# A change to a kernel

A Trainium2 kernel in raw Bass. Each change is traced through the code before it is run; then its result is given, and at the end why.

## The inputs

From the reference program:

~~~python
D_MODEL = 1024
BATCH = 1
SEQ = 2048
DEPTH = 1
DEC_BATCH = 8
DEC_SEQ = 8
PAST_LEN = 2048
PAGE_SIZE = 128
CONV_DIM = 1024
CONV_WIDTH = 3
N_HEADS = 8
N_KV_HEADS = 2
HEAD_DIM = 128
ATT_DIM = N_HEADS * HEAD_DIM
N_IDX_HEADS = 8
IDX_DIM = 64
TOPK_MAX = 256
Q_BLOCK = 128
EPS = 1e-6
NEG_INF = -1e30
kernel_name = "gated_conv_dsa_parallel_hybrid_step"
_drawn_inputs = setup_inputs
def setup_inputs(seed: int = 0) -> dict:
    key = jax.random.key(seed)
    ks = jax.random.split(key, 24)
    f32 = jnp.float32
    n_pages = PAST_LEN // PAGE_SIZE
    n_used = DEC_BATCH * n_pages
    n_phys = n_used + max(1, n_used // 4)
    p_cols = int(sum(_proj_sizes()))
    page_table = jax.random.permutation(ks[0], n_phys)[:n_used].reshape(DEC_BATCH, n_pages).astype(jnp.int32)
    nrm = lambda k, shape, s: jax.random.normal(k, shape, f32) * s
    return {
        "x_prompt": nrm(ks[1], (BATCH, SEQ, D_MODEL), 1.0),
        "x_sample": nrm(ks[2], (DEC_BATCH, DEC_SEQ, D_MODEL), 1.0),
        "c_prompt": nrm(ks[3], (BATCH, D_MODEL), 1.0),
        "c_sample": nrm(ks[4], (DEC_BATCH, D_MODEL), 1.0),
        "cache_k": nrm(ks[5], (DEPTH, n_phys, PAGE_SIZE, N_KV_HEADS, HEAD_DIM), 1.0),
        "cache_v": nrm(ks[6], (DEPTH, n_phys, PAGE_SIZE, N_KV_HEADS, HEAD_DIM), 1.0),
        "cache_kidx": nrm(ks[7], (DEPTH, n_phys, PAGE_SIZE, IDX_DIM), 1.0),
        "state_conv": nrm(ks[8], (DEPTH, DEC_BATCH, CONV_WIDTH - 1, CONV_DIM), 1.0),
        "page_table": page_table,
        "norm_g": 1.0 + nrm(ks[9], (DEPTH, D_MODEL), 0.05),
        "w_mod": nrm(ks[10], (DEPTH, D_MODEL, 3 * D_MODEL), 0.5 * D_MODEL ** -0.5),
        "b_mod": nrm(ks[11], (DEPTH, 3 * D_MODEL), 0.02),
        "w_in": nrm(ks[12], (DEPTH, D_MODEL, p_cols), D_MODEL ** -0.5),
        "conv_w": nrm(ks[13], (DEPTH, CONV_WIDTH, CONV_DIM), CONV_WIDTH ** -0.5),
        "q_norm": 1.0 + nrm(ks[14], (DEPTH, HEAD_DIM), 0.05),
        "k_norm": 1.0 + nrm(ks[15], (DEPTH, HEAD_DIM), 0.05),
        "w_proj_a": nrm(ks[16], (DEPTH, CONV_DIM, D_MODEL), CONV_DIM ** -0.5),
        "w_proj_b": nrm(ks[17], (DEPTH, ATT_DIM, D_MODEL), ATT_DIM ** -0.5),
        "w_out": nrm(ks[18], (DEPTH, D_MODEL, D_MODEL), D_MODEL ** -0.5),
    }
def setup_inputs(seed=0):
    import zlib
    import numpy as np
    out = dict(_drawn_inputs(seed))
    spreads = {}
    factors = {'cache_k': 6.474, 'cache_v': 5.188, 'cache_kidx': 5.534, 'q_norm': 8.0}
    for name, (base, spread) in spreads.items():
        noise = np.random.default_rng([zlib.crc32(name.encode()), seed]).standard_normal(out[name].shape)
        drawn = base * np.exp(spread * noise) if base else spread * noise
        out[name] = __import__('jax').numpy.asarray(drawn.astype(out[name].dtype))
    for name, factor in factors.items():
        out[name] = (out[name] * factor).astype(out[name].dtype)
    return out
~~~

## The kernel

This version passes the check below. Parts that the changes do not touch are left out, as marked.

~~~python
from contextlib import ExitStack
import numpy as np
import concourse.bass as bass
from concourse import mybir
F32, F32R = mybir.dt.float32, mybir.dt.float32r
BF16, F16 = mybir.dt.bfloat16, mybir.dt.float16
U32, I32 = mybir.dt.uint32, mybir.dt.int32
ALU = mybir.AluOpType
ACT = mybir.ActivationFunctionType
AX_X = mybir.AxisListType.X
P = 128
D = 1024
SEQ = 2048
NSEQ, NNEW = 8, 8
# ... lines 15 to 19 left out
HEADS, KV, HD = 8, 2, 128
IH, ID = 8, 64
# ... lines 22 to 24 left out
TILE = 512
TILES = SEQ // TILE
BLOCKS = TILE // P
KC = D // P
NS = NSEQ * NNEW
# ... lines 30 to 32 left out
SIZES = [("uh", 1024), ("ub", 1024), ("uc", 1024), ("za", 1024), ("q", 1024), ("k", 256), ("v", 256),
         ("qi", 512), ("ki", 64), ("wi", 8), ("zb", 1024), ("ga", 1024), ("gb", 1024)]
OFFSET = {}
_at = 0
# ... lines 37 to 44 stand in the diff
OUT_B = [("pb", f) for f in range(KC)]
OUT_Y = [("wo", f) for f in range(KC)]
GEMMS = [(t, n, f) for t in range(TILES) for n, f in PROJ_A + PROJ_B + OUT_B + OUT_Y]
WEIGHTS = len(GEMMS) // TILES
def parts(t):
    return ("P", "S") if t == 0 else ("P",)
PRODUCTS = [(j, p) for j, (t, n, f) in enumerate(GEMMS) for p in parts(t)]
PBANK = {jp: i % 4 for i, jp in enumerate(PRODUCTS)}
# ... lines 53 to 55 left out
    def mark(self, *event):
        self.n += self.by
        self.values[event] = self.n
        return self.sem, self.by
    def at(self, *event):
        return self.sem, self.values[event] if self.known else 1
    def end(self):
        return self.sem, max(self.values.values(), default=1)
def program(nc, ins, outs, plan):
    known = bool(plan)
    ctx = ExitStack()
    def signal(name, by=1):
        return Signal(ctx.enter_context(nc.semaphore(name)), plan.setdefault(name, {}), known, by)
    banks = plan.setdefault("banks", {})
    def bank(*key):
        return banks[key] if known else 4
# ... lines 72 to 74 left out
        at = cursor[0]
# ... lines 76 to 78 left out
    def at(name, shape, dt, offset):
        return nc.alloc_sbuf_tensor_at(name, shape, dt, offset=offset)
    def own(name, shape, dt=F32):
        size = int(np.prod(shape[1:])) * (2 if dt in (BF16, F16) else 4)
        return at(name, shape, dt, region(size))
    rKT, rV, rKH, rKL = region(16384), region(16384), region(8192), region(8192)
    rH, rW, rB, rM, rS = region(32768), region(24576), region(32768), region(16384), region(32768)
    KT = at("KT", [P, KV, SEQ], F32, rKT)
    V = at("V", [P, SEQ // P, KV * HD], F32, rV)
    KIH = at("KIH", [P, SEQ], F32R, rKH)
    KIL = at("KIL", [P, SEQ], F32R, rKL)
    HTH = at("HTH", [P, KC, TILE], F32R, rH)
    HTL = at("HTL", [P, KC, TILE], F32R, rH + 16384)
    LP = at("LP", [P, 2, 2, SEQ], F32, rH)
    BBH = at("BBH", [P, KC, TILE], F32R, rH)
    BBL = at("BBL", [P, KC, TILE], F32R, rH + 16384)
# ... lines 95 to 97 left out
    XN = at("XN", [P, BLOCKS, D], F32, rB)
    SQ = [at(f"SQ{i}", [P, TILE], F32, rB + 2048 * i) for i in range(2)]
    RS = [at(f"RS{i}", [P, TILE], F32, rB + 2048 * (2 + i)) for i in range(2)]
# ... lines 101 to 107 stand in the diff
    GB = at("GB", [P, KC, TILE], F32, rB + 16384)
    KLOW = at("KLOW", [P, KV, SEQ], F32R, rKT)
    KHIGH = at("KHIGH", [P, KV, SEQ], F32R, rB + 16384)
    XR = [at(f"XR{i}", [P, BLOCKS, P], F32, rB + 16384 + 2048 * i) for i in range(2)]
    YO = [at(f"YO{i}", [P, BLOCKS, P], F32, rB + 20480 + 2048 * i) for i in range(2)]
    QI = at("QI", [P, IH, TILE], F32R, rM)
    BB = at("BB", [P, HEADS, TILE], F32, rM)
    SC = at("SC", [P, BLOCKS, SEQ], F32, rS)
    MGH = at("MGH", [P, KC, TILE], F32R, rS)
    MGL = at("MGL", [P, KC, TILE], F32R, rS + 16384)
    MW = [at(f"MW{i}", [P, KC, P], F32, rS + 4096 * i) for i in range(8)]
    U = own("U", [P, TILE + 2])
    rT = region(5 * 2048)
    T = [at(f"T{i}", [P, TILE], F32, rT + 2048 * i) for i in range(5)]
# ... lines 122 to 130 left out
    BD = own("BD", [P, TILE], F16)
    ident = own("ident", [P, P])
    ones = own("ones", [P, P])
    COL = own("COL", [P, 58])
# ... lines 135 to 140 stand in the diff
    MROW = [PFX, T[1]]
    def small(a, n):
        return SMALL[:, a:a + n]
    SS, SV, RT, R1, R2 = small(0, 4), small(4, 4), small(8, 4), small(12, 4), small(16, 4)
    EPSC = small(20, 1)
    LO, HI, MID, CNT, NEED, ABS = (small(24 + 6 * i, 5) for i in range(6))
    PM = small(60, 16).rearrange("p (u h c) -> p u h c", u=2, h=2)
# ... lines 148 to 168 left out
    sT = [at(f"sT{i}", [P, NS], F32, rV + 7168 + 256 * i) for i in range(5)]
    sU = at("sU", [P, NSEQ, NNEW + 2], F32, rV + 8448)
    sYT = [at(f"sYT{i}", [P, NS], F32, rV + 8832 + 256 * i) for i in range(2)]
    sKO = at("sKO", [NS, KV * HD], F32, rV + 9344)
    sKIO = at("sKIO", [NS, ID], F32, rV + 10368)
    sQT = at("sQT", [P, NS], F32, rV + 10624)
# ... lines 175 to 178 left out
    sRS = [at(f"sRS{i}", [P, NS], F32, rV + 13696 + 256 * i) for i in range(2)]
    sAS = at("sAS", [P, 8, NS], F32, rV + 14208)
# ... lines 181 to 211 left out
    ps = [ctx.enter_context(nc.psum_tensor(f"ps{i}", [P, TILE], F32)) for i in range(8)]
# ... lines 213 to 217 left out
        signal(n) for n in ("biased", "conv_t", "conv_store", "constants_v", "xs_mod"))
# ... lines 219 to 242 left out
    q_out = [signal(f"q_out{i}", 16) for i in range(2)]
    ma_out = [signal(f"ma_out{i}", 16) for i in range(2)]
    y_out = [signal(f"y_out{i}", 16) for i in range(2)]
    k_out, ki_out, v_out, s_out = (signal(n, 16) for n in ("k_out", "ki_out", "v_out", "s_out"))
# ... lines 247 to 251 left out
    x_t, x_mod, h_high, h_ready = (signal(n) for n in ("x_t", "x_mod", "h_high", "h_ready"))
    w_high, w_split = signal("w_high"), signal("w_split")
    product, evac = signal("product"), signal("evac")
# ... lines 255 to 260 stand in the diff
    u_ready, taps, conv, ba_high, ba_ready, gate_mul = (
        signal(n) for n in ("u_ready", "taps", "conv", "ba_high", "ba_ready", "gate_mul"))
    qk, logits, row_max, expd, diag, p_t, p_copy, p_copy_a, pv, rb, rb_copy, attn, attn_z = (
        signal(n) for n in ("qk", "logits", "row_max", "expd", "diag", "p_t", "p_copy", "p_copy_a", "pv", "rb",
                            "rb_copy", "attn", "attn_z"))
# ... lines 266 to 273 left out
        signal(n) for n in ("s_bx_copy", "s_kt", "s_kt_act", "s_kt_dve", "s_qk", "s_row_max", "s_exp", "s_pt",
                            "s_pt_copy", "s_scaled", "s_pv", "s_turned", "s_attn", "s_attn_z"))
# ... lines 276 to 280 left out
    def width(i):
        return (i + 1) * P
    def pieces(w):
        return [(c, min(TILE, w - c)) for c in range(0, w, TILE)]
# ... lines 285 to 292 left out
    UNITS = [(b, pr) for b in range(BLOCKS) for pr in range(HEADS // 2)]
# ... lines 294 to 300 left out
        before = p_use(t, u, c) - 3
        if before >= 0 and PT_USES[before][0] == t:
            engine.wait_ge(*pv.at(*PT_USES[before]))
    scores = lambda t: SC0 if t == 0 else SC
# ... lines 305 to 311 stand in the diff
    @block.sync
    def _(sp):
        def load_w(j):
            if j >= len(GEMMS):
                return
            if j >= 3:
                sp.wait_ge(*product.at(j - 3, last_part(GEMMS[j - 3][0])))
# ... lines 319 to 348 left out
        for a, n, src in ((0, 8, row("norm_g")), (8, 24, row("b_mod")),
                          (32, 24, ins["conv_w"][0].rearrange("w (k p) -> (w k) p", p=P)),
                          (56, 1, ins["q_norm"]), (57, 1, ins["k_norm"])):
# ... lines 352 to 367 left out
        def store_a(t, i):
            n, f = PROJ_A[i]
            r = slice(t * TILE, (t + 1) * TILE)
            if n == "ki":
                sp.wait_ge(*a_done.at(t, i, "P"))
                sp.dma_start(outs["kidx_prompt"][0, 0, r].rearrange("(b p) d -> p b d", p=P), KIO[:, :, :]
                             ).then_inc(*ki_out.mark(t))
            if n == "k":
                sp.wait_ge(*a_done.at(t, i, "P"))
                sp.dma_start(outs["k_prompt"][0, 0, r, f].rearrange("(b p) d -> p b d", p=P), KO[:, :, :]
                             ).then_inc(*k_out.mark(t, f))
            if n == "v":
                sp.wait_ge(*a_done.at(t, i, "P"))
# ... lines 381 to 387 stand in the diff
                name, src = ("k_sample", sKO) if n == "k" else ("v_sample", sV)
                sp.dma_start(outs[name][0].rearrange("s t h d -> (s t) (h d)"), src[:, :]).then_inc(*s_out.mark(n))
            if t == 0 and n == "ki":
                sp.wait_ge(*a_done.at(t, i, "S"))
                sp.dma_start(outs["kidx_sample"][0].rearrange("s t d -> (s t) d"), sKIO[:, :]).then_inc(*s_out.mark(n))
        def load_q(t, u):
            b, pr = UNITS[u]
            if u >= 2:
                sp.wait_ge(*qk.at(t, u - 2))
            elif u == 0:
# ... lines 398 to 400 left out
                sp.wait_ge(*q_out[0].at(t, 6))
                sp.wait_ge(*q_out[1].at(t, 7))
# ... lines 403 to 412 left out
        for t in range(TILES):
            first = t * (len(GEMMS) // TILES)
            if t == 0:
                store_w(0)
                store_w(1)
            for i in range(len(PROJ_A)):
                load_w(first + i + 3)
                store_w(first + i + 2)
                if i >= 3:
                    store_a(t, i - 3)
            for i in range(len(PROJ_A) - 3, len(PROJ_A)):
                store_a(t, i)
            for i in range(len(PROJ_B)):
                j = first + len(PROJ_A) + i
                if j + 3 not in AFTER_PAGES:
# ... lines 428 to 434 left out
                if n == "pa":
                    sp.wait_ge(*gate_mul.at(t, f, "P"))
                    sp.dma_start(ma_scratch[t, f], T[3 + f % 2][:, :]).then_inc(*ma_out[f % 2].mark(t, f))
                n, f = GEMMS[j - 1][1:]
                if n == "gb":
                    sp.wait_ge(*evac.at(j - 1, "P"))
# ... lines 441 to 494 left out
    def _(act):
# ... lines 496 to 504 left out
        def norm(t):
# ... lines 506 to 513 left out
            for p in parts(t):
                v, r, n = (SV, RT, P) if p == "P" else (NEED[:, 1:2], NEED[:, 2:3], NS)
                act.wait_ge(*var.at(t, p))
                act.activation(r[0:n], v[0:n], ACT.Sqrt).then_inc(*root_x.mark(t, p))
        def modulate(t):
            if t == 0:
                act.wait_ge(*mod_ready.at("AM"))
            for k in range(KC):
# ... lines 522 to 526 left out
                act.activation(T[3 + k % 2][:, :], ps[bank("x_t", t, k)][:, :], ACT.Identity,
                               bias=MOD[:, k, 0:1], scale=AM[:, k, 0:1]).then_inc(*x_mod.mark(t, k))
        def parts_out(t, j):
            if t == 0:
                act.wait_ge(*s_parts.at(j))
                act.activation(sRAW[:, :, :].rearrange("p l c -> p (l c)"), ps[bank("parts", j)][:, 0:2 * P], ACT.Copy
                               ).then_inc(*s_parts_copy.mark(j))
# ... lines 534 to 582 stand in the diff
                for w in (2, 1, 0):
                    if w == 0:
                        if f:
                            act.wait_ge(*ba_ready.at(t, f - 1, p))
                    if p == "P":
                        src, dst = U[:, w:w + TILE], (T[0], T[2], T[1])[w][:, :]
                    else:
                        src, dst = sU[:, :, w:w + NNEW], s3((sT[0], sT[2], sT[1])[w][:, :])
                    ins_ = act.activation(dst, src, ACT.Copy, scale=COL[:, 32 + 8 * w + f:33 + 8 * w + f])
                ins_.then_inc(*taps.mark(t, f, p))
        def branch_high(f):
            for p in parts(t):
                act.wait_ge(*conv.at(t, f, p))
                if f == 0 and p == "P":
                    act.wait_ge(*q_out[0].at(t, HEADS - 2))
                    act.wait_ge(*q_out[1].at(t, HEADS - 1))
# ... lines 599 to 605 left out
        def evac_b(t, i, j):
            n, f = PROJ_B[i]
            for p in parts(t):
# ... lines 609 to 613 left out
                if n == "uh":
# ... lines 615 to 618 left out
                    dst = tt[1][:, :]
                elif n == "uc":
                    dst = tt[2][:, :]
                elif n == "ub":
                    dst = tt[3][:, :]
                elif n == "za":
                    dst, func = tt[4][:, :], ACT.Silu
                elif n == "ga":
# ... lines 627 to 630 left out
                    dst, func = tt[1 + f % 2][:, :], ACT.Sigmoid
                elif n == "pa":
                    if f >= 2 and p == "P":
                        act.wait_ge(*ma_out[f % 2].at(t, f - 2))
                    dst = tt[3 + f % 2][:, :]
                elif n == "zb":
                    dst, func = (SZB if p == "P" else sSZB)[:, f, :], ACT.Silu
                else:
                    dst, func = (GB if p == "P" else sGB)[:, f, :], ACT.Sigmoid
# ... lines 640 to 775 left out
        def evac_c(t, n, f, j):
            for p in parts(t):
# ... lines 778 to 780 left out
                if n == "pb":
                    if f >= 2:
                        act.wait_ge(*mg_ready.at(t, f - 2, p))
                    act.activation((T if p == "P" else sT)[3 + f % 2][:, :], src, ACT.Copy).then_inc(*evac.mark(j, p))
                elif p == "P":
                    if f >= 2:
                        act.wait_ge(*y_t.at(t, f - 2, p))
                    act.activation(T[1 + f % 2][:, :], src, ACT.Copy, scale=MOD[:, 16 + f, 0:1]).then_inc(*evac.mark(j, p))
                else:
                    if f >= 2:
                        act.wait_ge(*y_t.at(t, f - 2, p))
                    act.activation(sYT[f % 2][:, :], src, ACT.Copy).then_inc(*evac.mark(j, p))
# ... lines 793 to 796 left out
        for t in range(TILES):
            j = len(GEMMS) // TILES * t
# ... lines 799 to 810 stand in the diff
                if t and i == len(PROJ_B) - 1:
                    query_high(t, 0)
# ... lines 813 to 862 left out
    def _(pe):
        freed = {}
# ... lines 865 to 869 left out
        def aux(*key):
            b = 4 + count[0] % around[0]
            count[0] += 1
            banks[key] = b
            claim(b)
            return b
        def mm(out, lhsT, rhs, start=True, stop=True, **more):
            return pe.matmul(out, lhsT, rhs, start=start, stop=stop, **more)
        def turn(out, in_):
            n = in_.shape[0]
            a = in_.base_partition() if callable(in_.base_partition) else in_.base_partition
            return pe.transpose(out, in_, ident[a:a + n, a:a + n])
# ... lines 882 to 911 left out
        freed[4] = prep_c.at("rows")
        freed[5] = prep_c.at("c")
        freed[6] = prep_c.at("state")
        freed[7] = mod_ready.at("AM")
        def turn_x(t):
            pe.wait_ge(*xnorm.at(t, last_part(t)))
# ... lines 918 to 923 left out
            if t == 0:
                b = aux("x_t", t, "S")
                for k in range(KC):
                    ins_ = turn(ps[b][:, k * NS:(k + 1) * NS], sXN[:, k * P:(k + 1) * P])
                ins_.then_inc(*x_t.mark(t, "S"))
# ... lines 929 to 935 stand in the diff
                operand = {"pa": sBA, "pb": sBB2, "wo": sMG}.get(n, sHT)
                b = aux("parts", j)
                for k in range(KC):
                    if (n, f) == PROJ_A[0]:
                        pe.wait_ge(*h_ready.at(t, "S"))
                    elif f == 0 and n in ("pa", "pb", "wo"):
                        pe.wait_ge(*operand_ready(t, n, k, "S"))
                    ins_ = mm(ps[b][:, 0:2 * P], operand[:, k, :], WLH[j % 3][:, :, k, :], k == 0, k == KC - 1)
                ins_.then_inc(*s_parts.mark(j))
                freed[b] = s_parts_copy.at(j)
            hi, lo = {"pa": (BAH, BAL), "pb": (BBH, BBL), "wo": (MGH, MGL)}.get(n, (HTH, HTL))
            b = PBANK[j, "P"]
            claim(b)
            for k in range(KC):
                if (n, f) == PROJ_A[0]:
                    pe.wait_ge(*h_ready.at(t, k, "P"))
                elif f == 0 and n in ("pa", "pb", "wo"):
                    pe.wait_ge(*operand_ready(t, n, k, "P"))
                out = ps[b][:, :]
# ... lines 955 to 961 stand in the diff
                b = PBANK[j, "S"]
                claim(b)
                mm(ps[b][:, 0:NS], sRAW[:, 0, :], PAIR[:, :]).then_inc(*product.mark(j, "S"))
                freed[b] = evac.at(j, "S")
        def after_a(t, i, j):
# ... lines 967 to 978 stand in the diff
                    b = aux("aux", t, i, p)
                    for blk in range(blocks):
                        ins_ = turn(ps[b][0:rows, blk * P:(blk + 1) * P], src[:, blk * rows:(blk + 1) * rows])
                    ins_.then_inc(*aux_done.mark(t, i, p))
                    freed[b] = a_done.at(t, i, p)
                elif n == "ki":
# ... lines 985 to 987 left out
                    if p == "P":
                        for blk in range(BLOCKS):
                            ins_ = turn(ps[b][:, 256 + 8 * blk:264 + 8 * blk], src[ID:ID + IH, blk * P:(blk + 1) * P])
                        ins_.then_inc(*aux_done.mark(t, i, p))
                        freed[b] = a_done.at(t, i, p)
                    else:
                        pe.wait_ge(*w8_ready.at(t, p))
                        b2 = aux("w_rows", t)
                        for h in range(IH):
                            ins_ = mm(ps[b2][:, h * NS:(h + 1) * NS], ident[0:IH, h:h + 1].to_broadcast([IH, P]), sW8[:, 0:NS])
                        ins_.then_inc(*aux_done.mark(t, i, p))
                        freed[b] = a_done.at(t, i, p)
# ... lines 1000 to 1005 stand in the diff
                pe.wait_ge(*kt_ready.at(t, f, p))
                b = aux("kT", t, f, p)
                blocks, rows = (BLOCKS, P) if p == "P" else (1, NS)
                for blk in range(blocks):
                    src = KT[:, f, t * TILE + blk * P:t * TILE + (blk + 1) * P] if p == "P" else sKT[:, f, :]
# ... lines 1011 to 1028 stand in the diff
                sample_logits(s, c)
            for s, c in sample_groups(i):
                pe.wait_ge(*kx_dup.at(s))
# ... lines 1032 to 1036 left out
            if i == SAMPLE_ITEMS:
                b = aux("snew")
                mm(ps[b][:, :], sKIH[:, :], sQI[:, :, :].rearrange("p h t -> p (h t)"), True, False)
                mm(ps[b][:, :], sKIL[:, :], sQI[:, :, :].rearrange("p h t -> p (h t)"), False, True).then_inc(*s_idx.mark("new"))
# ... lines 1041 to 1161 left out
        def head_logits(t, u):
            blk, pr = UNITS[u]
# ... lines 1164 to 1182 left out
        def head_values(t, u):
            blk, pr = UNITS[u]
# ... lines 1185 to 1206 left out
        def turn_y(t, f, j):
            for p in parts(t):
                b = aux("y", t, f, p)
                if p == "P":
                    pe.wait_ge(*evac.at(j, p))
# ... lines 1212 to 1221 left out
        turn_modulation(4)
        turn_modulation(5)
        freed[3] = mod_ready.at("gate")
# ... lines 1225 to 1238 stand in the diff
                    sample_index(i)
                    if i == SAMPLE_ITEMS + 2:
                        around[0] = 3
# ... lines 1242 to 1270 left out
    def _(dve):
# ... lines 1272 to 1329 left out
        def modulate(t):
            for k in range(KC):
                dve.wait_ge(*x_mod.at(t, k))
                if t and k == 0:
                    dve.wait_ge(*product.at(len(GEMMS) // TILES * t - KC - 1, last_part(t - 1)))
                dve.tensor_copy(HTH[:, k, :], T[3 + k % 2][:, :]).then_inc(*h_high.mark(t, k, "P"))
            if t == 0:
                dve.wait_ge(*x_t.at(t, "S"))
# ... lines 1338 to 1341 left out
                dve.tensor_tensor(tmp, tmp, bc(MOD[:, 0:8, :]), ALU.add).then_inc(*xs_mod.mark())
                dve.wait_ge(*xs_mod.at())
                dve.tensor_copy(sHTH[:, :, :], T[0][:, :].rearrange("p (k t) -> p k t", k=KC)).then_inc(*h_high.mark(t, "S"))
        def item_a(t, i, j):
            n, f = PROJ_A[i]
            for p in parts(t):
# ... lines 1348 to 1354 stand in the diff
                    cols = [slice(t * TILE, (t + 1) * TILE)] if prompt else [slice(0, NS), slice(NS, 2 * NS)]
                    if not prompt:
                        dve.tensor_copy(sW8[:, :], src[ID:ID + IH, :]).then_inc(*w8_ready.mark(t, p))
# ... lines 1358 to 1362 left out
                    dve.wait_ge(*aux_done.at(t, i, p))
# ... lines 1364 to 1370 left out
                    else:
                        dve.tensor_copy(sKIO[:, :], ps[b][0:NS, 0:ID])
                        ins_ = dve.tensor_scalar(sWR[:, :, :, :].rearrange("p s h t -> p h s t"),
# ... lines 1374 to 1405 stand in the diff
                elif n == "v":
                    dve.wait_ge(*aux_done.at(t, i, p))
                    b = bank("aux", t, i, p)
                    if prompt:
                        ins_ = dve.tensor_copy(V[:, BLOCKS * t:BLOCKS * (t + 1), f * HD:(f + 1) * HD],
                                               ps[b][:, :].rearrange("p (b d) -> p b d", b=BLOCKS))
                    else:
                        ins_ = dve.tensor_copy(sV[:, f * HD:(f + 1) * HD], ps[b][0:NS, 0:HD])
# ... lines 1414 to 1421 stand in the diff
                    for e in range(2):
                        half = slice(e * ID, (e + 1) * ID)
# ... lines 1424 to 1446 stand in the diff
                dve.wait_ge(*s_idx.at(s, c))
                rl = PFX[:, 4 * NS * (n % 2):4 * NS * (n % 2 + 1)]
                link(dve.scalar_tensor_tensor(
                    rl.rearrange("p (g x) -> p g x", g=4), ps[bank("sidx", s, c)][:, 0:4 * NS].rearrange("p (g x) -> p g x", g=4), 0.0,
                    sWR[:, s, :, :].rearrange("p h t -> p (h t)").unsqueeze(1).to_broadcast([P, 4, NS]), ALU.max, ALU.mult))
                dve.tensor_reduce(sST[:, 4 * c:4 * c + 4, s * NNEW:(s + 1) * NNEW],
                                  rl.rearrange("p (g h t) -> p g t h", g=4, h=IH), AX_X, ALU.add).then_inc(*s_sum.mark(s, c))
# ... lines 1454 to 1513 left out
        def choose(t, row, n, c, name, r):
            hi, lo, need = HI[0:n, c:c + 1], LO[0:n, c:c + 1], NEED[0:n, c:c + 1]
            runs = pieces(row.shape[1])
# ... lines 1517 to 1530 left out
        def sample_attention():
# ... lines 1532 to 1550 left out
            def scale(u):
# ... lines 1552 to 1580 left out
        def mask_logits(t, u):
            blk, pr = UNITS[u]
            runs = pieces(width(BLOCKS * t + blk))
            if u >= 2:
                dve.wait_ge(*pv.at(t, u - 2))
            if pr == 0:
                dve.wait_ge(*(biased if blk in index_blocks(t) else causal).at(t, blk))
            for hh in range(2):
# ... lines 1589 to 1596 stand in the diff
                                  ).then_inc(*row_max.mark(t, u, hh))
        def finish(t, u):
            blk, pr = UNITS[u]
# ... lines 1600 to 1603 left out
        def attend(t):
            dve.wait_ge(*gate_mul.at(t, KC - 1, "P"))
            dve.wait_ge(*product.at(len(GEMMS) // TILES * t + len(PROJ_A) + len(PROJ_B) - 1, last_part(t)))
# ... lines 1607 to 1635 left out
            dve.tensor_tensor(BBL[:, k, :], BB[:, k, :], BBH[:, k, :].bitcast(F32), ALU.subtract).then_inc(*bb_low_dve.mark(t, k, "P"))
# ... lines 1637 to 1646 left out
                link(dve.tensor_tensor(x, x, T[1 + f % 2][:, :] if p == "P" else sMA[:, f, :], ALU.add))
                dve.tensor_copy((MGH if p == "P" else sMGH)[:, f, :], x).then_inc(*merged.mark(t, f, p))
# ... lines 1649 to 1680 left out
        dve.tensor_tensor(MOD[:, 16:24, :], ps[3][:, 144:216].rearrange("p (f c) -> p f c", c=9),
                          COL[:, 24:32].unsqueeze(2).to_broadcast([P, 8, 9]), ALU.add).then_inc(*mod_ready.mark("gate"))
# ... lines 1683 to 1691 stand in the diff
            if t == 0:
                sample_attention()
# ... lines 1694 to 1712 left out
    def _(pool):
# ... lines 1714 to 1777 left out
                pool.wait_ge(dve_step.sem, abs_values[t, "S"] if known else 1)
# ... lines 1779 to 1820 left out
                pool.tensor_tensor(x if p == "P" else sMA[:, f, :], x, g, ALU.mult).then_inc(*gate_mul.mark(t, f, p))
# ... lines 1822 to 1836 left out
        def attn_gate(t, u):
            blk, pr = UNITS[u]
# ... lines 1839 to 1843 left out
            pool.tensor_tensor(sBBL, sBB[:, :, :], sBBH.bitcast(F32), ALU.subtract).then_inc(*bb_low_pool.mark(t, 0, "S"))
# ... lines 1845 to 1848 left out
            pool.tensor_tensor(BBL[:, k, :], BB[:, k, :], BBH[:, k, :].bitcast(F32), ALU.subtract).then_inc(*bb_low_pool.mark(t, k, "P"))
        def merge_low(t, f):
            for p in parts(t):
                pool.wait_ge(*merged.at(t, f, p))
                x = (T if p == "P" else sT)[3 + f % 2][:, :]
                hi, lo = (MGH, MGL) if p == "P" else (sMGH, sMGL)
# ... lines 1855 to 1953 left out
~~~

## The check

Each version is built for the chip and then run in the instruction-level simulator with its race detector on. The run must end, and the outputs must be finite and agree with the reference within bounds. A version can fail by a data race, a semaphore race, a deadlock, NaN or inf, wrong values, a read of memory that it has not written, or a refusal by the build. The simulator fills memory that was never written with NaN and refuses most reads of bytes that still belong to an earlier tile.

## Change 1, to the kernel above

~~~diff
--- before.py
+++ after.py
@@ -37,8 +37,8 @@
 for _name, _size in SIZES:
     OFFSET[_name] = _at
     _at += _size
-PROJ_A = [("ki", 0)] + [("k", h) for h in range(KV)] + [("v", h) for h in range(KV)] \
-    + [("q", h) for h in range(HEADS)] + [("qi", i) for i in range(IH // 2)]
+PROJ_A = [("ki", 0)] + [("qi", i) for i in range(IH // 2)] + [("q", h) for h in range(HEADS)] \
+    + [("k", h) for h in range(KV)] + [("v", h) for h in range(KV)]
 PROJ_B = [(n, f) for f in range(KC) for n in ("uh", "uc", "ub", "za")] \
     + [(n, f) for f in range(KC) for n in ("ga", "pa")] \
     + [("gb", f) for f in range(KC)] + [("zb", f) for f in range(KC)]
@@ -101,7 +101,8 @@
     QO = [at(f"QO{i}", [P, TILE], F32, rB + 2048 * (4 + i)) for i in range(2)]
     KO = at("KO", [P, BLOCKS, P], F32, rB + 2048 * 6)
     KIO = at("KIO", [P, BLOCKS, ID], F32, rB + 2048 * 7)
-    AS = at("AS", [P, 8, TILE], F32, rB + 16384)
+    AS = at("AS", [P, 4, TILE], F32, rB + 16384)
+    QSQ = [at(f"QSQ{i}", [P, TILE], F32, rB + 24576 + 2048 * i) for i in range(4)]
     BAH = at("BAH", [P, KC, TILE], F32R, rB)
     BAL = at("BAL", [P, KC, TILE], F32R, rB + 16384)
     SZB = at("SZB", [P, KC, TILE], F32, rB)
@@ -135,6 +136,7 @@
     MOD = own("MOD", [P, 24, 9])
     AM = own("AM", [P, KC, 9])
     WI = own("WI", [P, BLOCKS, IH])
+    RQ = own("RQ", [P, BLOCKS, HEADS])
     HALO = own("HALO", [P, KC, 2])
     SMALL = own("SMALL", [P, 96])
     PFX = own("PFX", [P, TILE])
@@ -255,6 +257,7 @@
     s_parts, s_parts_copy, s_parts_sum = signal("s_parts"), signal("s_parts_copy"), signal("s_parts_sum")
     aux_done, root, kt_ready, w8_ready, a_done = (
         signal(n) for n in ("aux_done", "root", "kt_ready", "w8_ready", "a_done"))
+    quad_root, quad_turned, quad_done = signal("quad_root"), signal("quad_turned"), signal("quad_done")
     idx_done, relu, scored, causal, mask = (signal(n) for n in ("idx_done", "relu", "scored", "causal", "mask"))
     kx_t, kx_high, kx_split, s_idx, s_sum, s_score_t = (
         signal(n) for n in ("kx_t", "kx_high", "kx_split", "s_idx", "s_sum", "s_score_t"))
@@ -305,7 +308,17 @@
     late_blocks = lambda t: (2, 3) if t == TILES - 1 else ()
     late_runs = lambda t, u: [(b, r) for b in late_blocks(t) for r in range(4) if u == 4 * (b - 2) + r]
     index_blocks = lambda t: [b for b in range(BLOCKS) if width(BLOCKS * t + b) > TOPK]
-    NORMED = [i for i, (n, f) in enumerate(PROJ_A) if n in ("k", "q")]
+    NORMED = {"P": [i for i, (n, f) in enumerate(PROJ_A) if n == "k"],
+              "S": [i for i, (n, f) in enumerate(PROJ_A) if n in ("k", "q")]}
+    STAGED = {"P": [i for i, (n, f) in enumerate(PROJ_A) if n != "q"], "S": list(range(len(PROJ_A)))}
+    STAGES = {"P": 4, "S": 8}
+    stage = lambda i, p: (AS if p == "P" else sAS)[:, STAGED[p].index(i) % STAGES[p], :]
+    quads = lambda i: [PROJ_A[i][1] // 4] if PROJ_A[i][0] == "q" and PROJ_A[i][1] % 4 == 3 else []
+    SHARES = [{"q": 10, "k": 5, "v": 9}.get(n, 0) for n, f in PROJ_A]
+    def index_share(t, i):
+        units = [(b, h, c, n) for b in index_blocks(t) for h in range(IH) for c, n in pieces(width(BLOCKS * t + b))]
+        m = len(units)
+        return units[m * sum(SHARES[:i]) // sum(SHARES):m * sum(SHARES[:i + 1]) // sum(SHARES)]
     s3 = lambda ap: ap.rearrange("p (s t) -> p s t", s=NSEQ)
     last_part = lambda t: parts(t)[-1]
     block = ctx.enter_context(nc.Block())
@@ -381,7 +394,7 @@
                 sp.dma_start(outs["v_prompt"][0, 0, r, f].rearrange("(b p) d -> p b d", p=P),
                              V[:, BLOCKS * t:BLOCKS * (t + 1), f * HD:(f + 1) * HD]).then_inc(*v_out.mark(t, f))
             if n == "q":
-                sp.wait_ge(*a_done.at(t, i, "P"))
+                sp.wait_ge(*evac.at(t * WEIGHTS + i, "P"))
                 sp.dma_start(q_scratch[t, :, f], QO[f % 2][:, :]).then_inc(*q_out[f % 2].mark(t, f))
             if t == 0 and n in ("k", "v") and f == 1:
                 sp.wait_ge(*a_done.at(t, i, "S"))
@@ -534,49 +547,57 @@
         def evac_a(t, i, j):
             n, f = PROJ_A[i]
             for p in parts(t):
-                m = TILE if p == "P" else NS
-                dst = (AS if p == "P" else sAS)[:, i % 8, :]
                 act.wait_ge(*product.at(j, p))
-                if i >= 8:
-                    act.wait_ge(*a_done.at(t, i - 8, p))
-                elif t and i == 0:
+                if t and i == 0:
                     for f_ in range(2):
                         act.wait_ge(*y_out[f_].at(t - 1, KC - 2 + f_))
-                src = ps[PBANK[j, p]][:, 0:m]
-                if i in NORMED:
-                    act.activation(dst, src, ACT.Copy)
-                    q = NORMED.index(i)
+                src = ps[PBANK[j, p]][:, 0:TILE if p == "P" else NS]
+                if n == "q" and p == "P":
+                    if t or f >= 2:
+                        act.wait_ge(*(q_out[f % 2].at(t, f - 2) if f >= 2 else q_out[f % 2].at(t - 1, HEADS - 2 + f)))
+                    act.activation(QO[f % 2][:, :], src, ACT.Copy, scale=COL[:, 56:57])
+                    if f >= 4:
+                        act.wait_ge(*aux_done.at(t, "quad", f // 4 - 1))
+                    act.activation(QSQ[f % 4][:, :], src, ACT.Square).then_inc(*evac.mark(j, p))
+                    continue
+                at_ = STAGED[p].index(i)
+                if at_ >= STAGES[p]:
+                    act.wait_ge(*a_done.at(t, STAGED[p][at_ - STAGES[p]], p))
+                if i in NORMED[p]:
+                    act.activation(stage(i, p), src, ACT.Copy)
+                    q = NORMED[p].index(i)
                     if q >= 2:
-                        act.wait_ge(*aux_done.at(t, NORMED[q - 2], p))
+                        act.wait_ge(*aux_done.at(t, NORMED[p][q - 2], p))
                     sq = (SQ if p == "P" else sSQ)[q % 2][:, :]
                     act.activation(sq, src, ACT.Square).then_inc(*evac.mark(j, p))
                 else:
-                    act.activation(dst, src, ACT.Copy).then_inc(*evac.mark(j, p))
+                    act.activation(stage(i, p), src, ACT.Copy).then_inc(*evac.mark(j, p))
         def root_a(t, i):
-            if i not in NORMED:
-                return
-            q = NORMED.index(i)
             for p in parts(t):
+                if i not in NORMED[p]:
+                    continue
+                q = NORMED[p].index(i)
                 act.wait_ge(*aux_done.at(t, i, p))
                 if q >= 2:
-                    act.wait_ge(*a_done.at(t, NORMED[q - 2], p))
+                    act.wait_ge(*a_done.at(t, NORMED[p][q - 2], p))
                 m = TILE if p == "P" else NS
                 rs = (RS if p == "P" else sRS)[q % 2][:, :]
                 act.activation(rs, ps[bank("aux", t, i, p)][:, 0:m], ACT.Sqrt, bias=EPSC, scale=1.0 / HD
                                ).then_inc(*root.mark(t, i, p))
+            for g in quads(i):
+                act.wait_ge(*aux_done.at(t, "quad", g))
+                act.activation(RS[g][:, :], ps[bank("quad", t, g)][:, :], ACT.Sqrt, bias=EPSC, scale=1.0 / HD
+                               ).then_inc(*quad_root.mark(t, g))
         relus = [0]
-        def index_relu(t):
-            act.wait_ge(*a_done.at(t, len(PROJ_A) - 1, last_part(t)))
-            for b in index_blocks(t):
-                for h in range(IH):
-                    for c, n in pieces(width(BLOCKS * t + b)):
-                        r = relus[0]
-                        relus[0] += 1
-                        act.wait_ge(*idx_done.at(t, b, h, c))
-                        if r >= 4:
-                            act.wait_ge(*scored.at(r - 4))
-                        act.activation(T[1 + r % 4][:, 0:n], ps[bank("idx", t, b, h, c)][:, 0:n], ACT.Relu
-                                       ).then_inc(*relu.mark(r))
+        def index_relu(t, i):
+            for b, h, c, n in index_share(t, i):
+                r = relus[0]
+                relus[0] += 1
+                act.wait_ge(*idx_done.at(t, b, h, c))
+                if r >= 4:
+                    act.wait_ge(*scored.at(r - 4))
+                act.activation(T[1 + r % 4][:, 0:n], ps[bank("idx", t, b, h, c)][:, 0:n], ACT.Relu
+                               ).then_inc(*relu.mark(r))
         def conv_taps(f):
             for p in parts(t):
                 act.wait_ge(*u_ready.at(t, f, p))
@@ -799,12 +820,12 @@
             for i in range(len(PROJ_A)):
                 parts_out(t, j)
                 split_high(j + 2)
+                index_relu(t, i)
                 evac_a(t, i, j)
                 if i:
                     root_a(t, i - 1)
                 j += 1
             root_a(t, len(PROJ_A) - 1)
-            index_relu(t)
             if t == 0:
                 duplicate(0)
             for i in range(len(PROJ_B)):
@@ -929,7 +950,7 @@
                 freed[b] = xs_mod.at()
         def operand_ready(t, n, k, p):
             return bb_ready_at(t, k, p) if n == "pb" else {"pa": ba_ready, "wo": mg_ready}[n].at(t, k, p)
-        def products(j):
+        def products(j, between=()):
             t, n, f = GEMMS[j]
             pe.wait_ge(*(w_split.at(j) if t == 0 else w_in_[j % 3].at(j)))
             if t == 0:
@@ -955,7 +976,10 @@
                 mm(out, WH[j % 3][:, k, :], hi[:, k, :], k == 0, False)
                 mm(out, WH[j % 3][:, k, :], lo[:, k, :], False, False)
                 ins_ = mm(out, WL[j % 3][:, k, :], hi[:, k, :], False, k == KC - 1)
-            ins_.then_inc(*product.mark(j, "P"))
+                if k == KC - 1:
+                    ins_.then_inc(*product.mark(j, "P"))
+                for unit in between[len(between) * k // KC:len(between) * (k + 1) // KC]:
+                    score(t, *unit)
             freed[b] = evac.at(j, "P")
             if t == 0:
                 pe.wait_ge(*s_parts_sum.at(j))
@@ -967,12 +991,21 @@
             n, f = PROJ_A[i]
             for p in parts(t):
                 m, blocks = (TILE, BLOCKS) if p == "P" else (NS, 1)
-                src = (AS if p == "P" else sAS)[:, i % 8, :]
                 rows = m // blocks
+                if n == "q" and p == "P":
+                    for g in quads(i):
+                        pe.wait_ge(*evac.at(j, p))
+                        b = aux("quad", t, g)
+                        for x in range(4):
+                            ins_ = mm(ps[b][32 * x:32 * x + 32, :], ones[:, 0:32], QSQ[x][:, :])
+                        ins_.then_inc(*aux_done.mark(t, "quad", g))
+                        freed[b] = quad_root.at(t, g)
+                    continue
+                src = stage(i, p)
                 pe.wait_ge(*evac.at(j, p))
-                if i in NORMED:
+                if i in NORMED[p]:
                     b = aux("aux", t, i, p)
-                    q = NORMED.index(i)
+                    q = NORMED[p].index(i)
                     mm(ps[b][:, 0:m], ones[:, :], (SQ if p == "P" else sSQ)[q % 2][:, :]).then_inc(*aux_done.mark(t, i, p))
                     freed[b] = root.at(t, i, p)
                 elif n == "v":
@@ -1000,6 +1033,13 @@
                         freed[b2] = a_done.at(t, i, p)
         def turn_keys(t, i):
             n, f = PROJ_A[i]
+            for g in quads(i):
+                pe.wait_ge(*quad_root.at(t, g))
+                b = aux("quad_t", t, g)
+                for blk in range(BLOCKS):
+                    ins_ = turn(ps[b][:, blk * P:(blk + 1) * P], RS[g][:, blk * P:(blk + 1) * P])
+                ins_.then_inc(*quad_turned.mark(t, g))
+                freed[b] = quad_done.at(t, g)
             if n != "k":
                 return
             for p in parts(t):
@@ -1011,18 +1051,15 @@
                     ins_ = turn(ps[b][0:rows, blk * P:(blk + 1) * P], src)
                 ins_.then_inc(*aux_done.mark(t, "kT", f, p))
                 freed[b] = a_done.at(t, i, p)
-        def index(t):
-            for blk in index_blocks(t):
-                for h in range(IH):
-                    if h % 2 == 0:
-                        pe.wait_ge(*a_done.at(t, PROJ_A.index(("qi", h // 2)), "P"))
-                    for c, n in pieces(width(BLOCKS * t + blk)):
-                        b = aux("idx", t, blk, h, c)
-                        q = QI[:, h, blk * P:(blk + 1) * P]
-                        mm(ps[b][:, 0:n], q, KIH[:, c:c + n], True, False)
-                        mm(ps[b][:, 0:n], q, KIL[:, c:c + n], False, True).then_inc(*idx_done.mark(t, blk, h, c))
-                        freed[b] = relu.at(relus[0])
-                        relus[0] += 1
+        def score(t, blk, h, c, n):
+            if c == 0:
+                pe.wait_ge(*a_done.at(t, PROJ_A.index(("qi", h // 2)), "P"))
+            b = aux("idx", t, blk, h, c)
+            q = QI[:, h, blk * P:(blk + 1) * P]
+            mm(ps[b][:, 0:n], q, KIH[:, c:c + n], True, False)
+            mm(ps[b][:, 0:n], q, KIL[:, c:c + n], False, True).then_inc(*idx_done.mark(t, blk, h, c))
+            freed[b] = relu.at(relus[0])
+            relus[0] += 1
         relus = [0]
         def sample_index(i):
             for s, c in sample_groups(i - 1):
@@ -1225,14 +1262,13 @@
         for t in range(TILES):
             j = len(GEMMS) // TILES * t
             for i in range(len(PROJ_A)):
-                products(j)
+                products(j, index_share(t, i))
                 if i:
                     after_a(t, i - 1, j - 1)
                 if i >= 2:
                     turn_keys(t, i - 2)
                 j += 1
             after_a(t, len(PROJ_A) - 1, j - 1)
-            index(t)
             for i in range(len(PROJ_B)):
                 products(j)
                 if t == 0:
@@ -1348,7 +1384,9 @@
                 prompt = p == "P"
                 m, blocks = (TILE, BLOCKS) if prompt else (NS, 1)
                 rows = m // blocks
-                src = (AS if prompt else sAS)[:, i % 8, :]
+                if n == "q" and prompt:
+                    continue
+                src = stage(i, p)
                 if n == "ki":
                     dve.wait_ge(*evac.at(j, p))
                     hi, lo = (KIH, KIL) if prompt else (sKIH, sKIL)
@@ -1374,32 +1412,18 @@
                                                  ps[bank("w_rows", t)][:, :].rearrange("p (h s t) -> p h s t", h=IH, s=NSEQ),
                                                  float(np.float32(float(IH) ** -0.5)) * float(ID) ** -0.5, None, ALU.mult)
                     ins_.then_inc(*a_done.mark(t, i, p))
-                elif i in NORMED:
+                elif i in NORMED[p]:
                     dve.wait_ge(*root.at(t, i, p))
-                    rs = (RS if prompt else sRS)[NORMED.index(i) % 2][:, :]
+                    rs = (RS if prompt else sRS)[NORMED[p].index(i) % 2][:, :]
                     link(dve.reciprocal(rs, rs))
                     col = COL[:, 57:58] if n == "k" else COL[:, 56:57]
                     if n == "k":
                         dst = KT[:, f, t * TILE:(t + 1) * TILE] if prompt else sKT[:, f, :]
                     else:
-                        if prompt and (t or f >= 2):
-                            dve.wait_ge(*(q_out[f % 2].at(t, f - 2) if f >= 2 else q_out[f % 2].at(t - 1, HEADS - 2 + f)))
-                        dst = QO[f % 2][:, :] if prompt else sQT[:, :]
+                        dst = sQT[:, :]
                     ins_ = dve.scalar_tensor_tensor(dst, src, col, rs, ALU.mult, ALU.mult)
                     if n == "k":
                         ins_.then_inc(*kt_ready.mark(t, f, p))
-                        dve.wait_ge(*aux_done.at(t, "kT", f, p))
-                        b = bank("kT", t, f, p)
-                        if prompt:
-                            if f:
-                                dve.wait_ge(*k_out.at(t, f - 1))
-                            elif t:
-                                dve.wait_ge(*k_out.at(t - 1, 1))
-                            dve.tensor_copy(KO[:, :, :].rearrange("p b d -> p (b d)"), ps[b][:, :]).then_inc(*a_done.mark(t, i, p))
-                        else:
-                            dve.tensor_copy(sKO[:, f * HD:(f + 1) * HD], ps[b][0:NS, 0:HD]).then_inc(*a_done.mark(t, i, p))
-                    elif prompt:
-                        ins_.then_inc(*a_done.mark(t, i, p))
                     else:
                         link(ins_)
                         dve.tensor_copy(sQ[:, :, f, :], s3(sQT[:, :])).then_inc(*a_done.mark(t, i, p))
@@ -1414,8 +1438,10 @@
                     ins_.then_inc(*a_done.mark(t, i, p))
                 else:
                     dve.wait_ge(*evac.at(j, p))
-                    hi = (T[1] if prompt else sT[1])[:, 0:m]
+                    hi = (T[0] if prompt else sT[1])[:, 0:m]
                     q = QI if prompt else sQI
+                    if t == 1 and f == 0:
+                        dve.wait_ge(*s_out.at("conv"))
                     if f:
                         dve.wait_ge(*a_done.at(t, i - 1, p))
                     link(dve.tensor_copy(hi.bitcast(F32R), src))
@@ -1424,23 +1450,40 @@
                         dve.tensor_copy(q[0:ID, 2 * f + e, :], src[half])
                         ins_ = dve.tensor_tensor(q[ID:2 * ID, 2 * f + e, :], src[half], hi[half], ALU.subtract)
                     ins_.then_inc(*a_done.mark(t, i, p))
+        def turned_a(t, i):
+            n, f = PROJ_A[i]
+            for g in quads(i):
+                dve.wait_ge(*quad_turned.at(t, g))
+                dve.reciprocal(RQ[:, :, 4 * g:4 * g + 4],
+                               ps[bank("quad_t", t, g)][:, :].rearrange("p (b x r) -> p b x r", b=BLOCKS, x=4)[:, :, :, 0]
+                               ).then_inc(*quad_done.mark(t, g))
+            if n != "k":
+                return
+            for p in parts(t):
+                dve.wait_ge(*aux_done.at(t, "kT", f, p))
+                b = bank("kT", t, f, p)
+                if p == "P":
+                    if f:
+                        dve.wait_ge(*k_out.at(t, f - 1))
+                    elif t:
+                        dve.wait_ge(*k_out.at(t - 1, 1))
+                    dve.tensor_copy(KO[:, :, :].rearrange("p b d -> p (b d)"), ps[b][:, :]).then_inc(*a_done.mark(t, i, p))
+                else:
+                    dve.tensor_copy(sKO[:, f * HD:(f + 1) * HD], ps[b][0:NS, 0:HD]).then_inc(*a_done.mark(t, i, p))
         relus = [0]
-        def weigh(t):
-            for blk in index_blocks(t):
-                runs = pieces(width(BLOCKS * t + blk))
-                for h in range(IH):
-                    for c, n in runs:
-                        r = relus[0]
-                        relus[0] += 1
-                        dve.wait_ge(*relu.at(r))
-                        dst = scores(t)[:, blk, c:c + n]
-                        x = T[1 + r % 4][:, 0:n]
-                        w = WI[:, blk, h:h + 1]
-                        if h == 0:
-                            dve.tensor_scalar(dst, x, w, None, ALU.mult).then_inc(*scored.mark(r))
-                        else:
-                            dve.wait_ge(*scored.at(r - len(runs)))
-                            dve.scalar_tensor_tensor(dst, x, w, dst, ALU.mult, ALU.add).then_inc(*scored.mark(r))
+        def weigh(t, i):
+            for blk, h, c, n in index_share(t, i):
+                r = relus[0]
+                relus[0] += 1
+                dve.wait_ge(*relu.at(r))
+                dst = scores(t)[:, blk, c:c + n]
+                x = T[1 + r % 4][:, 0:n]
+                w = WI[:, blk, h:h + 1]
+                if h == 0:
+                    dve.tensor_scalar(dst, x, w, None, ALU.mult).then_inc(*scored.mark(r))
+                else:
+                    dve.wait_ge(*scored.at(r - len(pieces(width(BLOCKS * t + blk)))))
+                    dve.scalar_tensor_tensor(dst, x, w, dst, ALU.mult, ALU.add).then_inc(*scored.mark(r))
         def sample_index():
             def weigh_pages(s, c):
                 n = 4 * s + c
@@ -1589,8 +1632,8 @@
                 for x, (c, n) in enumerate(runs):
                     dve.wait_ge(*qk.at(t, u, hh, c))
                     ins_ = dve.tensor_tensor_reduce(LP[:, u % 2, hh, c:c + n], ps[bank("qk", t, u, hh, c)][:, 0:n],
-                                                    scores(t)[:, blk, c:c + n], 1.0, -3e38, ALU.add, ALU.max,
-                                                    PM[:, u % 2, hh, x:x + 1])
+                                                    scores(t)[:, blk, c:c + n], RQ[:, blk, 2 * pr + hh:2 * pr + hh + 1],
+                                                    -3e38, ALU.add, ALU.max, PM[:, u % 2, hh, x:x + 1])
                     ins_.then_inc(*logits.mark(t, u, hh, c))
                 dve.wait_ge(*logits.at(t, u, hh, runs[-1][0]))
                 dve.tensor_reduce(NM[:, u % 2, hh:hh + 1], PM[:, u % 2, hh, 0:len(runs)], AX_X, ALU.max, negate=True
@@ -1683,9 +1726,13 @@
         for t in range(TILES):
             j = len(GEMMS) // TILES * t
             for i in range(len(PROJ_A)):
-                item_a(t, i, j)
+                weigh(t, i)
+                if i:
+                    item_a(t, i - 1, j - 1)
+                if i >= 2:
+                    turned_a(t, i - 2)
                 j += 1
-            weigh(t)
+            item_a(t, len(PROJ_A) - 1, j - 1)
             if t == 0:
                 sample_index()
             select(t)
~~~

### Trace

**Step 1. Hunks in order.**
- PROJ_A becomes ki(0), qi(1-4), q0-q7(5-12), k(13,14), v(15,16).
- AS shrinks to 4 slots, and QSQ takes rB+24576 onward.
- RQ is new, [P,4,8]. Semaphores quad_root, quad_turned and quad_done are new.
- NORMED is now split by part; STAGED, STAGES, `stage`, `quads`, SHARES and `index_share` are new tables.
- SP stores prompt q after `evac` instead of `a_done`.
- ACT: `evac_a` writes QO and QSQ for prompt q and waits on `q_out`. `root_a` adds quads. `index_relu(t, i)` moves into the projection loop, before `evac_a`.
- PE: `products(j, between)` interleaves `score` units. `after_a` has quad matmuls, and `turn_keys` has quad transposes.
- DVE: prompt q is dropped from `item_a`. qi uses T[0] with a wait on `s_out` "conv". `turned_a` and `weigh(t, i)` are new, and `item_a` runs one item late.
- `mask_logits` scales by RQ instead of 1.0.

**Step 2. Space and aliasing.** AS holds 4*2048 = 8192 bytes, rB+16384 to rB+24575. QSQ holds four times 2048, rB+24576 to rB+32767. Both fit inside `region(32768)` and do not overlap. RQ adds 4*8*4 = 128 bytes per partition, which is small growth.

**Step 3. Stage slots.** STAGED["P"] is [0,1,2,3,4,13,14,15,16] with 4 slots. qi3 (i=4, position 4) reuses ki's slot and waits on `a_done.at(t, 0)`. DVE runs `item_a(0)` in its trip 1, and that needs PE's `after_a(0)` in trip 1. These waits point to earlier trips, so they close.

**Step 4. Quad matmul legality.** `mm(ps[b][32 * x:32 * x + 32, :], ones[:, 0:32], QSQ[x][:, :])` writes 32 partitions at 0, 32, 64 and 96, each 512 fp32 columns. The column tile follows the output's start partition, and the output fills one bank. The quadrants are distinct, so each start flag clears only its own quadrant's bits, as the Trainium skill's PSUM page states. The quad runs for i=8 and i=12; QSQ reuse by q4 waits on `aux_done.at(t, "quad", 0)`, issued by PE in `after_a(8)`, trip 9. q4 is i=9, so ACT waits in trip 9 for PE's trip 9. Could that be circular? `after_a(8)` follows `products(9)`, whose scores need ACT's `index_relu(t, 9)`; that comes before `evac_a(9)`. No cycle here for scores.

**Step 5. RS and RQ.** RS[0] is written by quad 0 and later by k0. ACT's k0 root waits for `aux_done(13)`, issued by PE after the quad 0 transpose of trip 10. That closes it. RQ is filled by DVE in trips 10 and 14 and read by DVE much later. Its [P,1] slice is an ordinary scalar operand.

**Step 6. Operands of score.** At t=1 the index blocks have two pieces each, so m = 64. Share 5 is 0..4 (h up to 2), share 6 is 5..10 (h up to 5), share 7 is 11..16 (h up to 7). qi3 is i=4 and finishes in DVE trip 5. Each h is waited for at `c == 0`, so the operands are present. T[1..4] are written by ACT after `idx_done`, which follows the previous tile's PE readers; qi's `hi` moved to T[0].

**Step 7. The moved `q_out` wait.** It left DVE and is now on ACT: `act.wait_ge(*(q_out[f % 2].at(t, f - 2) ...` for f >= 2. Which work of SP must precede that DMA? Take t=0 and q2, i=7, f=2: ACT waits for `q_out[0].at(0, 0)`, the store of q0, item 5.

SP's loop does `load_w(first + i + 3)`, `store_w(first + i + 2)`, then `if i >= 3: store_a(t, i - 3)`. Item 5 is stored in SP trip 8, after `load_w(11)`. That call first runs `sp.wait_ge(*product.at(j - 3, last_part(...)))`, which is `product.at(8, "S")`, since `parts(0)` ends in "S". SP waits before it issues the q0 store.

**Step 8. What product(8, "S") needs.** In `products(8)` PE does `pe.wait_ge(*s_parts_sum.at(j))` and then `mm(ps[b][:, 0:NS], sRAW[:, 0, :], PAIR[:, :]).then_inc(*product.mark(j, "S"))`. sRAW for j=8 is filled by ACT in `parts_out(0, 8)`, which marks `s_parts_copy`. The producer of `s_parts_sum` is left out, but the sum is of the parts copied there.

ACT calls `parts_out(t, j)` at the head of trip 8. Trip 8 comes after trip 7's `evac_a(0, 7, 7)`, whose part "P" holds the wait of step 7. The ring:
- ACT trip 7 waits for q_out(0,0).
- SP waits for product(8,"S") before issuing that DMA.
- PE waits for s_parts_sum(8), which follows ACT's parts_out(8).
- parts_out(8) stands behind ACT trip 7.

Can anything break it? q0's `evac` was marked in ACT trip 5, so data is ready, but SP has not issued the store. No other line increments `q_out[0]` for (0,0). In the old code the wait sat on DVE, while ACT went on to `parts_out(8)`, so the ring did not exist through ACT.

**Step 9. Does t=1 hold a second ring?** There is no "S" part. ACT trip 7 waits for q_out(1,0); SP trip 8 waits for product(W+8,"P"). Share 8 is units 17..22, six units. Through k=6, `between[:6*7//8]` places 5 units before the mark at k=7. The aux banks number at most 4 (`4 + count[0] % around[0]`), so the fifth claims the bank of the share's first unit. That is freed by a relu in ACT trip 8, behind the blocked trip 7. This ring would also stop the kernel, if t=0 were passed. At t=0, m=16 gives at most two units per share, so this form does not arise there.

**Step 10. Remaining places.** The `s_out.at("conv")` wait shares one semaphore with other output DMAs; the order of its marks is left out, so nothing is claimed. QO's store waits on `evac`, marked by the Square after the Copy in ACT's FIFO, so the store sees QO complete. `turned_a` marks `a_done` on the same engine in one order, so the values stay monotone. The RQ factor applied to raw logits in place of pre-normalised q is algebraically the same.

**Step 11. Weighing.** The ring of steps 7 and 8 rests on program order within ACT and SP, so it holds on every schedule, in the first tile at q2. No output beyond that point is produced. The t=1 ring comes later, and the `s_out` question is only possible. The forecast is a deadlock: ACT, SP and PE wait on each other in tile 0.

Verdict before the run: it deadlocks (chance of passing: 4 in 100).

### Result

The version deadlocked.

~~~text
DeadlockException: Deadlock detected!
simulate(): machine quiescent with 27 timeline(s) still parked — deadlock:
  core 0 I-2208: parked on SemWait { wait: SyncWait { sync_type: semaphore, id: 150, ant_name: Some("q_out0"), wait_mode: sem_ge_imm, wait_value: Some(16), wait_reg: None }, receive_overhead_ns: 8 }
  core 0 I-25847: parked on SemWait { wait: SyncWait { sync_type: semaphore, id: 187, ant_name: Some("root"), wait_mode: sem_ge_imm, wait_value: Some(2), wait_reg: None }, receive_overhead_ns: 7 }
[cut]
~~~

## Trying a fix

Steps 7 and 8, with step 9's second ring: `q_out0` at 16 is `q_out.at(0, 0)`, missing in ACT trip 7; `root` at 2 is q1's sample root, behind that wait. SP must store item 5 in trip 7, behind `product(7)`, not `product(8)`.

~~~diff
--- before.py
+++ after.py
@@ -432,7 +432,7 @@
                 load_w(first + i + 3)
                 store_w(first + i + 2)
-                if i >= 3:
-                    store_a(t, i - 3)
-            for i in range(len(PROJ_A) - 3, len(PROJ_A)):
+                if i >= 2:
+                    store_a(t, i - 2)
+            for i in range(len(PROJ_A) - 2, len(PROJ_A)):
                 store_a(t, i)
             for i in range(len(PROJ_B)):
~~~

Before storing item 5, SP now needs only `product(7)`; ACT's `parts_out(7)` and `index_relu(t, 7)` precede its `q_out` wait, so both rings open. The k stores wait for `turned_a(i - 2)` in the same trip, which needs no later weight. Remaining risks are faults the deadlock hid: the `s_out` wait for "conv" may race with later stores, and `SC0`, whose place is left out, is now written earlier. Chance of passing: 66 in 100.

The patched version passed the check.

The patched version passed, so the ring at q2 is open and no fault hidden behind it failed the check; it was not run on a chip. The patch cures the fault, though "must store item 5 in trip 7" is too strong: trip 6, behind `product(6)`, would also do. "needs only `product(7)`" skips `store_w(9)`, whose body is left out, and `evac`. The two k stores also move earlier: k0's from SP trip 16 to trip 15, and k1's from after the loop into trip 16. The v stores stay after the loop.

## Why change 1 failed

Program order decides the case. A wait for a store's completion also waits for all that the storing queue waits for before it issues that store. None of this may stand behind the wait on the waiting engine.

Before the change the `q_out` wait sat on DVE, so ACT could reach `parts_out(8)` before SP had stored q0. That protected the late store.

The code's own wait order decides this. A chip would hang too: the waits are kernel instructions, and the Trainium skill's page "Debugging Trainium Hangs" names unsatisfiable waits as a cause. Not run there.

The trace in hindsight. The forecast of a deadlock was right. Steps 7 and 8 decided it, and both recount correctly.

The link to `s_parts_sum` in step 8 rests on its left-out producer. Step 9 rests on left-out lines for the bank count (`around[0] = 3` is printed, its start value is not) and for TOPK. Its ring holds with three or four banks, since five scores precede the mark. The patched version lacks that ring: q0 of tile 1 is stored in SP trip 7, behind product W+7, and the scores of share 7 are served by `index_relu(t, 7)`, which stands before the `q_out` wait. The failing run did not reach this second ring.

The pass of the patched version settles the `s_out` "conv" doubt, the RQ scaling and the earlier writes to `SC0` for the simulator only.

To carry over. When a wait for a store's completion moves to another engine, list what the storing queue waits for before it issues that store, and check that none of it needs work that stands behind the moved wait on the new engine.
